# A change to a kernel

A Trainium2 kernel in raw Bass. Each change is traced through the code before it is run; then its result is given, and at the end why.

## The inputs

From the reference program:

~~~python
D_MODEL = 1024
BATCH = 1
SEQ = 512
DEPTH = 1
N_META = 16
BLOCK = 128
LEAD = BLOCK
FOX_HD = 64
FOX_HEADS = D_MODEL // FOX_HD
FOX_W = FOX_HEADS * FOX_HD
RET_HEADS = 4
RET_DK = D_MODEL // (2 * RET_HEADS)
RET_DV = 2 * RET_DK
RET_QK = RET_HEADS * RET_DK
RET_V = RET_HEADS * RET_DV
D_FF = ((8 * D_MODEL // 3 + 127) // 128) * 128
IN_SIZES = (FOX_W, FOX_W, FOX_W, FOX_HEADS, RET_QK, RET_QK, RET_V, RET_V, D_MODEL, D_MODEL)
N_IN = sum(IN_SIZES)
IN_SPLITS = [int(s) for s in np.cumsum(IN_SIZES)[:-1]]
EPS = 1e-6
GN_EPS = 1e-5
ROPE_BASE = 10000.0
FORGET_BIAS_INIT = 3.0
NEG = -1e30
_first_inputs = first_inputs
_narrow_inputs = first_inputs
CHUNK = 64
EPS_2 = 1e-5
N_BRANCH = 2
GMLP_BLOCK = 128
GMLP_WIDTH = 1024
GMLP_GROUPS = 8
GMLP_GDIM = GMLP_WIDTH // GMLP_GROUPS
SSM_INNER = 2 * D_MODEL
SSM_HEAD_DIM = 64
SSM_HEADS = SSM_INNER // SSM_HEAD_DIM
SSM_GROUPS = 4
SSM_HPG = SSM_HEADS // SSM_GROUPS
SSM_STATE = 128
SSM_CONV = 4
SSM_CHUNK = CHUNK
def setup_inputs(seed=0):
    out = dict(first_inputs(seed))
    for name, value in second_inputs(seed + 1).items():
        if name != "x":
            out[name + "_2"] = value
    for name, value in third_inputs(seed + 2).items():
        if name != "x":
            out[name + "_3"] = value
    return out
def setup_inputs(seed=0):
    import zlib
    import numpy as np
    out = dict(_drawn_inputs(seed))
    spreads = {}
    factors = {}
    for name, (base, spread) in spreads.items():
        noise = np.random.default_rng([zlib.crc32(name.encode()), seed]).standard_normal(out[name].shape)
        drawn = base * np.exp(spread * noise) if base else spread * noise
        out[name] = jnp.asarray(drawn.astype(out[name].dtype))
    for name, factor in factors.items():
        out[name] = (out[name] * factor).astype(out[name].dtype)
    return out
~~~

## The kernel

This version passes the check below. Parts that the changes do not touch are left out, as marked.

~~~python
from contextlib import ExitStack
import numpy as np
import concourse.bass as bass
from concourse import mybir
F32 = mybir.dt.float32
ALU = mybir.AluOpType
ACT = mybir.ActivationFunctionType
AX = mybir.AxisListType
P = 128
T = 512
META = 16
TM = T + META
# ... lines 13 to 27 left out
U_SUMS = W_SUMS + 24 * P
# ... lines 29 to 45 left out
class Own:
    def __init__(self, sem):
        self.sem, self.n, self.eng = Signal(sem, 0), 0, None
    def of(self, eng):
        self.eng = eng
        return self
# ... lines 52 to 55 left out
    def wait(self, n=None):
        self.eng.wait_ge(*self.sem(self.n if n is None else n))
# ... lines 58 to 122 left out
class Kernel:
    def __init__(self, nc, ctx):
        self.nc, self.ctx = nc, ctx
        self.sems = Semaphores(nc, ctx, 146)
        self.own_act, self.own_dve, self.own_pool = (Own(ctx.enter_context(nc.semaphore(f"own_{name}"))) for name in ("act", "dve", "pool"))
# ... lines 128 to 137 left out
    def bank(self, b, width=T, rows=P, at=0):
        return self.ps[0:rows, b * T + at:b * T + at + width]
    def wide(self, b, width, rows=P):
        return self.bank(b, rows=rows) if width == T else self.ps[0:rows, b * T:(b + 2) * T].rearrange("p (h n) -> p h n", n=T)[:, :, 0:HALF]
    def sb(self, ctx, name, width, rows=P):
        return ctx.enter_context(self.nc.sbuf_tensor(name, [rows, width], F32))
def split(ap):
    return ap.rearrange("p (h n) -> p h n", n=HALF)
class TileNorm:
    def __init__(self, K, X, U, gain, eps, made, width=T, bank=6):
        self.K, self.X, self.U, self.gain, self.eps, self.made, self.width, self.first_bank = K, X, U, gain, eps, made, width, bank
        self.acc, self.first_r = self.place(SCRATCH), self.place(SCRATCH + 3 * TM)
        self.sq = [self.place(SCRATCH + TM), self.place(SCRATCH + 2 * TM)]
# ... lines 151 to 164 left out
    def square(self, c):
        return self.sq[c % 2] if c else self.acc
    def prime_act(self, act):
        act.activation(self.K.primed[:, :], self.K.ones[:, 0:1], ACT.Ln)
# ... lines 169 to 174 left out
        act.activation(self.u(c), self.x(c), ACT.Copy, scale=self.gain(c)).then_inc(self.unscaled.h, 1)
# ... lines 176 to 194 left out
    def root_act(self, act):
        K, own = self.K, self.K.own_act.of(act)
        r = self.r() if self.width == T else split(self.r())
        act.wait_ge(*self.summed(1))
        own(act.activation(r, K.wide(self.first_bank, self.width), ACT.Ln, scale=1.0 / D, bias=K.eps[self.eps][:, :]))
        own.wait()
        act.activation(r, r, ACT.Exp, scale=-0.5).then_inc(self.rooted.h, 1)
class ScaledNorm(TileNorm):
# ... lines 203 to 207 left out
    def prime_act(self, act):
        act.activation(self.K.primed[:, :], self.K.ones[:, 0:1], ACT.Ln)
# ... lines 210 to 214 left out
        act.activation(self.u(c), self.x(c), ACT.Copy, scale=self.gain(c)).then_inc(self.unscaled.h, 1)
# ... lines 216 to 235 left out
class DoubleNorm(ScaledNorm):
# ... lines 237 to 251 left out
        K = self.K
# ... lines 253 to 259 left out
        act.activation(self.second_square(c), self.x(c), ACT.Square, scale=self.gain(c)).then_inc(self.squared.h, 1)
        if c == 0:
            act.wait_ge(*self.gained(1))
        act.activation(self.u(c), self.x(c), ACT.Copy, scale=self.K.gains[:, c:c + 1]).then_inc(self.unscaled.h, 1)
# ... lines 264 to 282 left out
    def root_act(self, act):
        K, own, r, second = self.K, self.K.own_act.of(act), self.first_r, self.second_r
        act.wait_ge(*self.summed(1))
        own(act.activation(r, K.bank(6), ACT.Ln, scale=1.0 / D, bias=K.eps[self.eps][:, :]))
        own.wait()
        act.activation(second, r, ACT.Exp, scale=-1.0).then_inc(self.rooted.h, 1)
        act.wait_ge(*self.rooted(1))
        act.activation(r, r, ACT.Exp, scale=-0.5).then_inc(self.rooted.h, 1)
        act.wait_ge(*self.weighed(1))
        own(act.activation(second, second, ACT.Ln, scale=1.0 / D, bias=K.eps[self.second_eps][:, :]))
        own.wait()
        act.activation(second, second, ACT.Exp, scale=-0.5).then_inc(self.rooted.h, 1)
    def scale_dve(self, dve, done):
        K, own, first, second = self.K, self.K.own_dve.of(dve), self.first_r, self.second_r
# ... lines 297 to 307 left out
class FeedForward:
    BANK = {1: 6, 2: 0, 6: 1, 3: 2, 4: 3, 5: 4, 7: 5}
    UP_ORDER, DOWN_ORDER = (1, 2, 3, 6, 5, 7, 4), (1, 2, 6, 5, 7, 3, 4)
    def __init__(self, K, X, U, up, down, norm, width=T, conv=None, out=None):
        self.K, self.X, self.U, self.up, self.down, self.norm, self.width, self.conv, self.out = K, X, U, up, down, norm, width, conv, out
# ... lines 313 to 349 left out
        K = self.K
# ... lines 351 to 366 left out
    def sums_pool(self, pool, plan, k):
        K, own = self.K, self.K.own_pool.of(pool)
# ... lines 369 to 382 left out
    def hidden_sums_pool(self, pool, p):
        own = self.K.own_pool.of(pool)
        (b11, b12), (b21, b22) = ([self.hidden(2 * p + j, k) for k in range(2)] for j in range(2))
        t1, t2, t4 = (self.hidden_sum(i, p) for i in range(3))
        pool.wait_ge(*self.products(2 * p + 2))
        own(pool.tensor_tensor(t1, b12, b11, ALU.subtract))
        own.wait()
        own(pool.tensor_tensor(t2, b22, t1, ALU.subtract))
# ... lines 391 to 407 left out
        K, norm, up = self.K, self.norm, self.up
# ... lines 409 to 426 left out
        K, up = self.K, plan is self.up
# ... lines 428 to 546 left out
    def first_dve(self, dve):
        K, norm = self.K, self.norm
# ... lines 549 to 560 left out
        t1, t2, t4 = (by(self.work(U_SUMS + i * KD // 2 * self.H, KD // 2 * self.H), self.H) for i in range(3))
        dve.wait_ge(*norm.scaled(KD))
        dve.tensor_tensor(t1, b12, b11, ALU.subtract).then_inc(self.half_sums.h, 1)
        dve.wait_ge(*self.half_sums(1))
        dve.tensor_tensor(t2, b22, t1, ALU.subtract).then_inc(self.half_sums.h, 1)
# ... lines 566 to 575 left out
    def five_dve(self, dve, j, at):
        own = self.K.own_dve.of(dve)
# ... lines 578 to 591 left out
    def convolve_dve(self, dve, g):
        K, own = self.K, self.K.own_dve.of(dve)
# ... lines 594 to 601 left out
        before = [own(dve.tensor_scalar(acc[ct], raw[ct], weight[ct][0], vector(K, name_b)(channel[ct]), ALU.mult, ALU.add))
                  for ct in range(2)]
# ... lines 604 to 617 left out
    def down_dve(self, dve, j, c):
        own, at, up = self.K.own_dve.of(dve), 2 * c * TM, self.up.groups
# ... lines 620 to 659 left out
class Halves:
# ... lines 661 to 676 left out
    def first_sums(self, eng, own, p, count):
        b11, b12, b21, b22 = (self.tiles(p, count, j, part) for j in range(2) for part in range(2))
        t1, t2, t4 = (by(self.sum(i, p, count), self.H) for i in range(3))
        own(eng.tensor_tensor(t1, b12, b11, ALU.subtract))
        own.wait()
        own(eng.tensor_tensor(t2, b22, t1, ALU.subtract))
# ... lines 683 to 693 left out
class Sevens:
# ... lines 695 to 697 left out
    def __init__(self, K, plans, banks, sums_at, parts_at, made=None, after=None, by_token=(), made_before=0):
        self.K, self.banks, self.sums_at, self.parts_at, self.made, self.made_before = K, banks, sums_at, parts_at, made, made_before
        self.after, self.by_token = after, by_token
# ... lines 701 to 718 left out
    def bank(self, x):
        return by(self.K.bank(self.banks[x]), self.H)
# ... lines 721 to 728 left out
    def sums_pool(self, pool, n, before_last=lambda: None):
        K, own = self.K, self.K.own_pool.of(pool)
# ... lines 731 to 755 left out
    def token_sums_pool(self, pool, n):
        own = self.K.own_pool.of(pool)
# ... lines 758 to 807 left out
        K = self.K
# ... lines 809 to 867 left out
    def five_into_dve(self, dve, j, c22):
        own = self.K.own_dve.of(dve)
# ... lines 870 to 883 left out
    def held_five_dve(self, dve, j):
        own, p = self.K.own_dve.of(dve), self.parts_at
# ... lines 886 to 900 left out
    def residual_dve(self, dve, j, X, tile, at):
        own, first, H = self.K.own_dve.of(dve), tile * TM, self.H
# ... lines 903 to 927 left out
class FirstMixer:
    def __init__(self, K, d, tables, X, U, plans, scratch, norm):
        self.K, self.d, self.tables, self.X, self.U, self.plans, self.scratch, self.norm = K, d, tables, X, U, plans, scratch, norm
        self.V = lambda name: vector(K, name)
# ... lines 932 to 945 left out
    def places(self):
# ... lines 947 to 951 left out
        self.cos, self.sin, self.t1 = A.put(TM), A.put(TM), A.put(TM)
# ... lines 953 to 963 left out
        self.sq, self.rr = self.ga + D, self.ga + D + 2 * TM
# ... lines 965 to 977 left out
    def take_signals(self):
        K = self.K
        self.s = {name: K.sems.take(n) for name, n in dict(
            line_loaded=32, line_cleared=1, line_scaled=1, line_made=2, line_copied=2, line_stored=16,
            loaded=16 * 4, ret_loaded=16 * 4, cleared=1, turned_meta=1,
            zs=1, ups=1, folded=1, exps=1, logs=1, sums=1, cm_masked=1, cm_made=1, cm_copied=1,
# ... lines 984 to 991 left out
        A, S, tb = self.A, self.s, self.tables
# ... lines 993 to 999 left out
        A, S, tb = self.A, self.s, self.tables
# ... lines 1001 to 1038 left out
    def gpsimd(self, pool):
        A, S, U = self.A, self.s, self.U
# ... lines 1041 to 1061 left out
        own, side, outs = self.K.own_pool.of(pool), self.side, self.outs
# ... lines 1063 to 1095 left out
        A, S = self.A, self.s
# ... lines 1097 to 1103 left out
        S = self.s
# ... lines 1105 to 1120 left out
        K, plan = self.K, self.plans["fox_f"]
# ... lines 1122 to 1132 left out
        K, A, S = self.K, self.A, self.s
# ... lines 1134 to 1136 left out
        pe.matmul(K.bank(2, rows=NSA_HEADS), A(self.bucket, NSA_HEADS, rows), A(self.hot + part * T, T, rows), start=True, stop=True)\
          .then_inc(S["line_made"].h, 1)
    def bias_line_dve(self, dve, part):
        K, A, S = self.K, self.A, self.s
# ... lines 1141 to 1143 left out
        K, A, S = self.K, self.A, self.s
# ... lines 1145 to 1158 left out
        K, S, U, plan = self.K, self.s, self.U, self.plans["fox_k"]
# ... lines 1160 to 1176 left out
    def key_square(self, n):
        return self.A(self.sq + (n % 2) * TM, TM)
# ... lines 1179 to 1181 left out
        K, S = self.K, self.s
# ... lines 1183 to 1188 left out
    def query_squares_pe(self, pe, j):
        K, A, S = self.K, self.A, self.s
        pe.wait_ge(*S["squared"](KD + j + 1))
        pe.wait_ge(*S["rooted"](KD + j))
        for i in range(2):
            last = pe.matmul(K.bank(6 + i), K.head_ones[:, :], A(self.sq + i * T, T), start=True, stop=True)
        last.then_inc(S["summed"].h, 1)
    def query_job_pe(self, pe, j):
        S = self.s
# ... lines 1198 to 1216 left out
        K, A, S, plan = self.K, self.A, self.s, self.plans["fox_v"]
# ... lines 1218 to 1243 left out
        K, A, S = self.K, self.A, self.s
# ... lines 1245 to 1280 left out
        A, S = self.A, self.s
# ... lines 1282 to 1294 left out
        K, A, S = self.K, self.A, self.s
# ... lines 1296 to 1307 left out
        K, A, S = self.K, self.A, self.s
# ... lines 1309 to 1317 left out
        K, A, S = self.K, self.A, self.s
# ... lines 1319 to 1322 left out
        A, S = self.A, self.s
# ... lines 1324 to 1330 left out
        K, A, S = self.K, self.A, self.s
# ... lines 1332 to 1373 left out
        S, plan = self.s, self.plans[name]
# ... lines 1375 to 1377 left out
        before = dict(ret_q=0, ret_k=2)[name]
        return plan.done(at // 2) if at % 2 else S["side"](before + at // 2 + 1)
    def channel_tile_pe(self, pe, name, c, src, stride):
        K, S, plan = self.K, self.s, self.plans[name]
# ... lines 1382 to 1393 left out
        K, S, U = self.K, self.s, self.U
# ... lines 1395 to 1440 left out
        S = self.s
# ... lines 1442 to 1455 left out
        K, A, S = self.K, self.A, self.s
# ... lines 1457 to 1502 left out
        S = self.s
# ... lines 1504 to 1518 left out
    def scalar(self, act):
        K, A, S, V = self.K, self.A, self.s, self.V
        own = K.own_act.of(act)
# ... lines 1522 to 1524 left out
        for n in range(KD):
# ... lines 1526 to 1531 left out
            if n == 2:
                act.wait_ge(*S["folded"](1))
                act.activation(A(self.fa, TM, H), A(self.fa, TM, H), ACT.Exp).then_inc(S["exps"].h, 1)
                act.wait_ge(*S["exps"](1))
                act.activation(A(self.fa, TM, H), A(self.fa, TM, H), ACT.Ln, bias=1.0).then_inc(S["logs"].h, 1)
        self.early.one_act(act, 0)
        self.key_root_act(act, own, KD - 1)
        for j in range(4):
            act.wait_ge(*self.early.read_all(j + 1))
            act.wait_ge(*S["summed"](KD + j))
            act.activation(A(self.sq, 2 * T), A(self.q + 2 * j * T, 2 * T), ACT.Square).then_inc(S["squared"].h, 1)
# ... lines 1543 to 1547 left out
            own(act.activation(r, self.query_sums(), ACT.Ln, scale=1.0 / 64, bias=A(self.eps, 1)))
            own.wait()
            act.activation(r, r, ACT.Exp, scale=-0.5).then_inc(S["rooted"].h, 1)
# ... lines 1551 to 1574 left out
    def key_root_act(self, act, own, n):
        S, r = self.s, self.key_inverse(n)
# ... lines 1577 to 1579 left out
        own(act.activation(split(r), self.key_sums(), ACT.Ln, scale=1.0 / 64, bias=self.A(self.eps, 1)))
        own.wait()
        act.activation(r, r, ACT.Exp, scale=-0.5).then_inc(S["rooted"].h, 1)
    def attention_act(self, act):
        K, A, S = self.K, self.A, self.s
# ... lines 1585 to 1587 left out
        for s in range(n + 8):
# ... lines 1589 to 1599 left out
            if s < n:
# ... lines 1601 to 1603 left out
                act.activation(Ls, Ls, ACT.Exp, scale=-1.0, bias=A(self.stat_min + c, 1), accum_out=A(self.stat_sum + c, 1))\
# ... lines 1605 to 1607 left out
            if s >= PAIR_UNITS:
                if rel == 0:
                    mm = A(self.mm + ((p - 1) % 2) * P, P)
                    act.wait_ge(*S["meta_less"](p))
                    act.activation(mm, mm, ACT.Exp, scale=-1.0).then_inc(S["meta_probs"].h, 1)
# ... lines 1613 to 1626 left out
        K, A = self.K, self.A
# ... lines 1628 to 1644 left out
    def retention_act(self, act):
        K, A, S, V = self.K, self.A, self.s, self.V
        ends = self.late_ends(("one", "open"))
        act.wait_ge(*S["ret_loaded"](16 * 4))
        for h in range(RET_HEADS):
# ... lines 1650 to 1659 left out
            act.activation(A(self.rstd, NT), A(self.rstd, NT), ACT.Sqrt).then_inc(S["rooted_ret"].h, 1)
# ... lines 1661 to 1663 left out
        A, S, V, D = self.A, self.s, self.V, self.side
# ... lines 1665 to 1684 left out
    def vector(self, dve):
        K, A, S, V = self.K, self.A, self.s, self.V
        own = K.own_dve.of(dve)
# ... lines 1688 to 1726 left out
        A, S = self.A, self.s
# ... lines 1728 to 1732 left out
        K, A, S = self.K, self.A, self.s
# ... lines 1734 to 1750 left out
        K, A, S = self.K, self.A, self.s
# ... lines 1752 to 1764 left out
        K, A, S = self.K, self.A, self.s
# ... lines 1766 to 1805 left out
        K, A, S = self.K, self.A, self.s
# ... lines 1807 to 1820 left out
        A, S = self.A, self.s
# ... lines 1822 to 1824 left out
    def total_dve(self, dve, own, p):
        A, S = self.A, self.s
# ... lines 1827 to 1833 left out
        dve.reciprocal(total, total).then_inc(S["shared"].h, 1)
    def tail_dve(self, dve, p):
        A, S = self.A, self.s
# ... lines 1837 to 1840 left out
    def rope_dve(self, dve, own, name, h):
        K, A, S = self.K, self.A, self.s
        place = self.place(name, h)
        out, w, n = (A(self.rq + h * T, T), T, h) if name == "ret_q" else (A(self.rk + h * TM, TM), TM, RET_HEADS + h)
        t1, cos, sin = A(self.t1, w), A(self.cos, w), A(self.sin, w)
# ... lines 1846 to 1849 left out
        for e in range(2):
            own(dve.tensor_tensor(t1[half(1 - e)], out[half(e)], sin[half(e)], ALU.mult))
# ... lines 1852 to 1854 left out
        dve.tensor_tensor(out, out, t1, ALU.add).then_inc(S["roped"].h, 1)
    def retention_dve(self, dve, own):
        K, A, S, V = self.K, self.A, self.s, self.V
# ... lines 1858 to 1861 left out
        for h in range(RET_HEADS):
# ... lines 1863 to 1892 left out
            own(dve.reciprocal(rstd, rstd))
# ... lines 1894 to 1907 left out
        S, D = self.s, self.side
# ... lines 1909 to 1929 left out
        A, S, D = self.A, self.s, self.outs
# ... lines 1931 to 1960 left out
class SecondMixer:
# ... lines 1962 to 1966 left out
        self.K, self.d, self.tables, self.X, self.U, self.plans, self.line, self.norm = K, d, tables, X, U, plans, sums, norm
        self.V = lambda name: vector(K, name)
# ... lines 1969 to 1989 left out
    def places(self):
# ... lines 1991 to 2009 left out
        self.zs, self.sq, self.gacc = self.seg, self.ab, self.ab + 2 * T
# ... lines 2011 to 2013 left out
        K = self.K
# ... lines 2015 to 2023 left out
        A, S, tb, d = self.A, self.s, self.tables, self.d
# ... lines 2025 to 2032 left out
        A, S, d = self.A, self.s, self.d
# ... lines 2034 to 2061 left out
        S = self.s
# ... lines 2063 to 2082 left out
        K, S = self.K, self.s
# ... lines 2084 to 2132 left out
        K, S = self.K, self.s
# ... lines 2134 to 2180 left out
        S = self.s
# ... lines 2182 to 2197 left out
        K, A, S = self.K, self.A, self.s
# ... lines 2199 to 2209 left out
        K, A, S = self.K, self.A, self.s
# ... lines 2211 to 2223 left out
        K, A, S = self.K, self.A, self.s
# ... lines 2225 to 2234 left out
        K, A, S = self.K, self.A, self.s
# ... lines 2236 to 2242 left out
        K, A, S = self.K, self.A, self.s
# ... lines 2244 to 2259 left out
        K, A, S = self.K, self.A, self.s
# ... lines 2261 to 2267 left out
        K, A, S = self.K, self.A, self.s
# ... lines 2269 to 2275 left out
        K, A, S = self.K, self.A, self.s
# ... lines 2277 to 2280 left out
    def gpsimd(self, pool):
        A, S = self.A, self.s
        pool.wait_ge(*self.norm.made(KD))
        pool.memset(A(self.eps, 1), 1e-5).then_inc(S["cleared"].h, 1)
        own, D = self.K.own_pool.of(pool), self.dense
# ... lines 2286 to 2334 left out
    def add_square_pool(self, pool, t):
        A, S = self.A, self.s
# ... lines 2337 to 2341 left out
        pool.tensor_tensor(acc, acc, A(self.sq + (t % 2) * T, T), ALU.add).then_inc(S["added"].h, 1)
    def relative_pool(self, pool, j):
        A, S = self.A, self.s
# ... lines 2345 to 2354 left out
        A, S = self.A, self.s
# ... lines 2356 to 2360 left out
    def scalar(self, act):
        K, A, S, V = self.K, self.A, self.s, self.V
        own = K.own_act.of(act)
# ... lines 2364 to 2366 left out
        act.activation(A(self.small + 2, 1, H), A(self.small + 1, 1, H), ACT.Exp).then_inc(S["rates"].h, 1)
        act.wait_ge(*S["folded"](1))
        dt = A(self.dt, T, H)
        own(act.activation(dt, dt, ACT.Exp))
        own.wait()
        act.activation(dt, dt, ACT.Ln, bias=1.0).then_inc(S["logs"].h, 1)
# ... lines 2373 to 2406 left out
        for j in range(12):
            D.one_act(act, j)
            if j == 1:
                rstd = A(self.rstd, NT * GMLP_GROUPS)
                act.wait_ge(*S["measured"](1))
                own(act.activation(rstd, rstd, ACT.Ln, bias=A(self.eps, 1)))
                own.wait()
                act.activation(rstd, rstd, ACT.Exp, scale=-0.5).then_inc(S["rooted_v"].h, 1)
# ... lines 2415 to 2445 left out
    def token_exps_act(self, act):
        A, S = self.A, self.s
        n = NT * SSM_HEADS
        act.wait_ge(*S["by_token"](1))
        act.activation(A(self.dk, n), A(self.dk, n), ACT.Exp)
        act.activation(A(self.end_n, n), A(self.end_n, n), ACT.Exp).then_inc(S["token_exps"].h, 1)
# ... lines 2452 to 2478 left out
        A, S = self.A, self.s
# ... lines 2480 to 2483 left out
    def decays_act(self, act, j):
        A, S = self.A, self.s
        at = (j % 2) * 2 * T
        act.wait_ge(*S["rel"](j + 1))
        act.activation(A(self.seg + at, 2 * T), A(self.seg + at, 2 * T), ACT.Exp).then_inc(S["decays"].h, 1)
        if j > IN_PSUM:
            act.wait_ge(*S["aged"](j))
        act.activation(self.age(j), A(self.ab + at, 2 * T), ACT.Exp).then_inc(S["aged_raw"].h, 1)
# ... lines 2492 to 2499 left out
    def square_act(self, act, t):
        A, S = self.A, self.s
# ... lines 2502 to 2507 left out
        else:
            if t > 2:
                act.wait_ge(*S["added"](self.adds_until(t - 2)))
            out = A(self.sq + (t % 2) * T, T)
# ... lines 2512 to 2515 left out
        A, S = self.A, self.s
# ... lines 2517 to 2526 left out
        A, S = self.A, self.s
# ... lines 2528 to 2532 left out
    def group_root_act(self, act, own, g):
        K, A, S = self.K, self.A, self.s
# ... lines 2535 to 2538 left out
        own(act.activation(r, K.bank(5), ACT.Ln, scale=1.0 / (4 * P), bias=A(self.eps, 1)))
        own.wait()
        act.activation(r, r, ACT.Exp, scale=-0.5).then_inc(S["groot"].h, 1)
    def vector(self, dve):
        K, A, S, V = self.K, self.A, self.s, self.V
        own = K.own_dve.of(dve)
# ... lines 2545 to 2645 left out
        A, S = self.A, self.s
# ... lines 2647 to 2689 left out
        K, A, S = self.K, self.A, self.s
# ... lines 2691 to 2694 left out
        own(dve.tensor_tensor(z, K.bank(4, rows=SSM_HEADS), self.norm.r()[H], ALU.mult))
# ... lines 2696 to 2713 left out
        K, A, S = self.K, self.A, self.s
# ... lines 2715 to 2723 left out
        acc, bank = self.A(self.bt + place * T, T), self.bank_of(place)
# ... lines 2725 to 2735 left out
        K, A, S = self.K, self.A, self.s
# ... lines 2737 to 2841 left out
class ThirdMixer:
# ... lines 2843 to 2859 left out
        self.out_side = ApartHalves(K.work, WORK, self.mixed, T, K.work, lambda i, p: self.rr + i * 2 * T + p * HALF_BANK)
    def places(self):
        A = self.A = Arena(self.K.work, WORK)
        self.mixed = A.put(KD * T)
        self.r, self.k, self.v = (A.put(4 * T) for _ in range(3))
        self.low, self.glow = A.put(T), A.put(T)
        self.bonus = A.put(4 * T)
        self.ar = A.put(8 * T)
        self.bias = A.put(7 * 2 * T)
        self.w1, self.kv2, self.win = self.bias, self.bias + 4096, self.bias + 5120
        self.ks = self.bias + NSA_HEADS * BIAS_W
        self.q = A.put(4 * T)
        self.vv = A.put(2 * T + HEAD)
        self.L, self.pt = A.put(3 * T), A.put(2 * T)
        self.lc, self.ptc = A.put(8 * CW), A.put(2 * P)
        self.kc, self.vbd = A.put(2 * CW), A.put(8 * HEAD)
        self.hid_k, self.hid_v = A.put(2 * CMP), A.put(8 * CW)
        self.w2, self.b2k, self.b2v = A.put(2 * HEAD), A.put(HEAD), A.put(HEAD)
        self.kx = A.put(3 * HEAD)
        self.gates, self.gw, self.seen = A.put(NT * GATE_W), A.put(HALF_BANK + GATE_W), A.put(1)
        self.ms, self.kms, self.ngain = A.put(48), A.put(1), A.put(3)
        self.stat_min, self.stat_sum = A.put(64), A.put(64)
        self.tail, self.cmp_stat = A.put(8), A.put(24)
        self.tmp = A.put(T)
        self.q_raw, self.k_raw, self.kv_raw = self.mixed, self.mixed + 4 * T, self.r
        self.sq_q, self.sq_k = self.L, self.mixed + 6 * T
        rest = self.mixed + 4 * T
        wide = (A.put(T),)
        self.pts, self.Ls = (self.pt, self.pt + T, rest, rest + T, *wide), (self.L, self.L + T, self.L + 2 * T, rest + 2 * T)
        self.lcs = (self.lc, rest + 3 * T, rest + 3 * T + 8 * CW, self.tmp)
        self.f = [self.mixed + i * T for i in range(4)] + [self.L + i * T for i in range(5)] + [rest + i * T for i in range(4)]
        nsa_top = A.top
        A.top = self.bias + (-self.bias) % P
        self.si, self.rr = A.put(8 * T), A.put(8 * T)
        self.an, self.vn = A.put(4 * T), A.put(4 * T)
        A.top = max(A.top, nsa_top)
        self.starts, self.lora, self.centre = A.put(T), A.put(T), A.put(P)
        self.masks = self.tmp
        self.ends = A.put(RWKV_TILES * CHUNKS)
        self.eps = A.put(1)
        self.st = self.mixed + 4 * T
        self.be, self.ce = (self.low, self.lora), (self.starts, self.hid_k)
        self.g2 = self.k
        self.bn, self.cn = 0, 4 * T
    def take_signals(self):
        K = self.K
        self.s = {name: K.sems.take(n) for name, n in dict(
            const_a=16 * 4, const_b=16 * 6, bias_landed=16 * P // LINES, lora_landed=16 * 2, scan_landed=16,
            cleared=1, k_cleared=1, mix_weights=1,
            kv_laid=1, kv_scaled=2, windows=4, q_done=3, q_squared=4, q_means=1, q_rooted=1, q_scaled=4, q_turned=4, q_ready=4,
            k_done=2, kv_copied=4, k_means=1, k_rooted=1, k_scaled=1, k_turned=2, k_ready=2, gates_read=2,
# ... lines 2911 to 2917 stand in the diff
    def take_scan_signals(self):
        K = self.K
        self.z = {name: K.sems.take(n) for name, n in dict(
            g2_landed=16, be_ready=4, v_turned=4, v_copied=4, bca_turned=4, bca_copied=4, scb=4, scb_masked=4, st_masked=4, ab_copied=4, rk_masked=4, scc=4, scc_masked=4,
            inv1=4, w0=4, w0_copied=4, l1=4, l1_copied=4, l2=4, l2_copied=4, l2_grown=4, l3=4, l3_copied=4, l3_grown=4, l4=4, l4_grown=4,
            m1=4, m1_copied=4, x16=4, m2=4, m2_grown=4, m3=4, m3_copied=4, x32=4, m4=4, m4_grown=4, gu=4, gu_copied=4,
            mt_copied=4, qt=4, qt_ready=4, fed=4, chained=24, state=28, y_started=4, y_done=4, y_copied=4,
            mean=4, squared=4, var=4, inverse=4, lifted=4, logged=2, gate=4, gate_copied=4,
            scaled=4, shifted=4, out=4, out_even=2, halves_early=1, halves_late=1).items()}
        self.made = K.sems.take(KD)
    def early_sync(self, sp):
        A, S, d, tb = self.A, self.s, self.d, self.tables
        sp.wait_ge(*self.norm.made(KD))
        sp.dma_start(A(self.gw, HALF_BANK + GATE_W), d["w_in_3"][0][(KD - 1) * P:KD * P, 1024:1024 + HALF_BANK + GATE_W])\
            .then_inc(S["const_a"].h, 16)
        for i in range(2):
            sp.dma_start(by(A(self.w1 + i * KK * P, KK * P), P), d["cmp_w1_3"][0][i].rearrange("(k p) m -> p k m", p=P))\
                .then_inc(S["const_a"].h, 16)
        sp.dma_start(A(self.seen, 1), tb["cmp_seen"]).then_inc(S["const_a"].h, 16)
        for at, src in ((self.w2, d["cmp_w2_3"][0][0]), (self.w2 + HEAD, d["cmp_w2_3"][0][1])):
            sp.dma_start(A(at, HEAD), src).then_inc(S["const_b"].h, 16)
        for at, i in ((self.b2k, 0), (self.b2v, 1)):
            sp.dma_start(A(at, HEAD), d["cmp_b2_3"][0][i, 0:HEAD].partition_broadcast(P)).then_inc(S["const_b"].h, 16)
        sp.dma_start(A(self.starts, T), tb["starts64"]).then_inc(S["const_b"].h, 16)
        sp.dma_start(A(self.centre, P), tb["head_centre"]).then_inc(S["const_b"].h, 16)
        sp.dma_start(A(self.lora, T, half(0)), d["w2_3"][0]).then_inc(S["lora_landed"].h, 16)
        sp.dma_start(A(self.lora, T, half(1)), d["a2_3"][0]).then_inc(S["lora_landed"].h, 16)
    def sync(self, sp):
        A, S, Z, d, tb = self.A, self.s, self.z, self.d, self.tables
        self.weights(sp, "nsa_in")
        self.weights(sp, "nsa_last")
        sp.wait_ge(*S["hidden"](1))
        for p in range(0, P, LINES):
            shifted = bass.AP(self.scratch.tensor, P - 1 - p, [[2 * T - 1, LINES], [2 * T * LINES, NSA_HEADS], [1, BIAS_W]])
            sp.dma_start(by(A(self.bias, NSA_HEADS * BIAS_W, slice(p, p + LINES)), BIAS_W), shifted).then_inc(S["bias_landed"].h, 16)
        self.weights(sp, "rwkv_in")
        self.weights(sp, "rwkv_rest")
        self.weights(sp, "w_out3")
        sp.wait_ge(*S["rw_ready"](2 * RWKV_SEVENS))
        sp.dma_start(self.tokens_of_x(), by(self.store, T)).then_inc(S["x_back"].h, 16)
        sp.wait_ge(*S["y_copied"](4))
        sp.dma_start(A(self.masks, 8 * HEAD), tb["chunk_masks"]).then_inc(S["scan_landed"].h, 16)
        sp.wait_ge(*Z["qt_ready"](4))
        sp.wait_ge(*Z["mt_copied"](4))
        sp.dma_start(A(self.g2, T), d["g2_3"][0]).then_inc(Z["g2_landed"].h, 16)
        self.weights(sp, "w_out3_last")
    def weights(self, sp, name):
        self.K.stream.run(sp, self.plans[name])
    def tokens_of_x(self):
        return by(self.X[:, 0:KD * TM], TM)[:, :, 0:T]
    def gpsimd(self, pool):
# ... lines 2969 to 2976 left out
        own, D = self.K.own_pool.of(pool), self.inputs
# ... lines 2978 to 2986 left out
        for t in range(RWKV_TILES):
            f = self.feature_buffers(t)
            pool.wait_ge(*S["summed_w"](t + 1))
            pool.tensor_tensor(f["sg"], f["cl"], f["sg"], ALU.subtract).then_inc(S["ex_ready"].h, 1)
            pool.wait_ge(*S["kk_ready"](t + 1))
            pool.tensor_tensor(f["ma"], f["a"], f["kk"], ALU.mult).then_inc(S["ma_ready"].h, 1)
            pool.wait_ge(*S["exps"](t + 1))
# ... lines 2994 to 3007 left out
    def feature_buffers(self, t):
        at = [self.A(x, T) for x in self.f]
        odd = t % 2
        return dict(sg=at[9 if odd else 0], a=at[10 if odd else 1], sq=at[11 if odd else 2], cl=at[12 if odd else 3],
                    kk=at[4], ma=at[5], k2=at[6], t1=at[7], e_pos=at[8])
# ... lines 3013 to 3175 left out
    def lora_pe(self, pe, t):
        K, A, S = self.K, self.A, self.s
        f = self.lora + t * P
        if t == 0:
            pe.wait_ge(*S["low_ready"](1))
            pe.wait_ge(*S["lora_landed"](16 * 2))
            pe.wait_ge(*S["k_ready"](2))
        else:
            pe.wait_ge(*S["lora_read"](t))
        pe.matmul(K.bank(0), A(f, P, half(0)), A(self.low, T, half(0)), start=True, stop=True)
        pe.matmul(K.bank(1), A(f, P, half(1)), A(self.low, T, half(1)), start=True, stop=True).then_inc(S["lora_done"].h, 1)
    def kk_sum_pe(self, pe, t):
        K, S = self.K, self.s
        pe.wait_ge(*S["kk_squared"](t + 1))
# ... lines 3190 to 3193 left out
        else:
            pe.wait_ge(*S["kk_rooted"](1))
        pe.matmul(K.bank(3), K.head_ones[:, :], self.feature_buffers(t)["sq"], start=True, stop=True).then_inc(S["kk_summed"].h, 1)
    def bonus_pe(self, pe, t):
        K, S = self.K, self.s
        pe.wait_ge(*S["t1_ready"](t + 1))
        if t < RWKV_TILES - 1:
            pe.wait_ge(*S["kk_rooted"](t + 2))
        else:
            pe.wait_ge(*S["bonus_copied"](t))
        pe.matmul(K.bank(3), K.head_ones[:, :], self.feature_buffers(t)["t1"], start=True, stop=True)\
            .then_inc(S["bonus_summed"].h, 1)
# ... lines 3206 to 3215 left out
    def attention_pe(self, pe):
# ... lines 3217 to 3223 left out
        for s in range(n + 5):
            if s < n:
                i, _, j, g, br = units[s]
                pe.wait_ge(*(S["scaled"](s - 1) if s > 1 else S["lora_read"](4)))
# ... lines 3228 to 3243 left out
    def weigh_four_pe(self, pe, units, four):
# ... lines 3245 to 3248 left out
        elif four == 8:
            pe.wait_ge(*S["kk_rooted"](4))
# ... lines 3251 to 3279 left out
    def scalar(self, act):
# ... lines 3281 to 3305 left out
        act.activation(A(self.ms, 32), A(self.ms, 32), ACT.Sqrt).then_inc(S["q_rooted"].h, 1)
        act.wait_ge(*S["k_means"](1))
        act.activation(A(self.ms + 32, 16), A(self.ms + 32, 16), ACT.Sqrt).then_inc(S["k_rooted"].h, 1)
# ... lines 3309 to 3318 left out
        act.activation(A(self.low, T, half(0)), A(self.low, T, half(0)), ACT.Tanh).then_inc(S["low_ready"].h, 1)
        act.activation(A(self.glow, T), A(self.glow, T), ACT.Sigmoid).then_inc(S["low_ready"].h, 1)
# ... lines 3321 to 3346 left out
        act.activation(A(self.kms, 1, slice(0, 2 * CMP)), A(self.kms, 1, slice(0, 2 * CMP)), ACT.Sqrt).then_inc(S["kc_rooted"].h, 1)
        self.square_kk_act(act, 1)
        self.lora_act(act, 1)
        self.inputs.one_act(act, 3)
        self.rwkv_stay_act(act, 3)
        self.root_kk_act(act, 1)
        self.exps_act(act, 1)
        act.wait_ge(*S["kc_turned"](1))
        for g in range(NSA_GROUPS):
            act.activation(A(self.kc + g * CW, CMP, half(g)), K.ps[half(g), 2 * T + 256 + g * CMP:2 * T + 256 + (g + 1) * CMP], ACT.Copy,
                           scale=A(self.ngain, 1, half(g))).then_inc(S["kc_ready"].h, 1)
        self.bonus_act(act, 0)
        self.square_kk_act(act, 2)
        self.lora_act(act, 2)
        self.inputs.one_act(act, 4)
        self.rwkv_stay_act(act, 4)
        self.root_kk_act(act, 2)
        self.exps_act(act, 2)
        self.bonus_act(act, 1)
        self.square_kk_act(act, 3)
        self.lora_act(act, 3)
        self.rwkv_stay_act(act, 5)
        self.root_kk_act(act, 3)
        self.exps_act(act, 3)
        self.bonus_act(act, 2)
        self.rwkv_stay_act(act, 6)
        self.bonus_act(act, 3)
        self.attention_act(act)
        self.scan_act(act)
    def rwkv_stay_act(self, act, k):
        K, A, S = self.K, self.A, self.s
        for n in (2 * k, 2 * k + 1):
            tile = RWKV_ORDER[n]
            act.wait_ge(*self.rwkv_done(n))
            act.activation(A(self.r + tile * T, T), self.rwkv_raw(n), ACT.Copy, scale=self.V("rwkv_mix")(RWKV_IN + tile))\
                .then_inc(S["rw_stay"].h, 1)
    def lora_act(self, act, t):
        K, S, V, f = self.K, self.s, self.V, self.feature_buffers(t)
        act.wait_ge(*S["lora_done"](t + 1))
        if t == 0:
            act.wait_ge(*S["q_turned"](4))
        elif t == 1:
            act.wait_ge(*S["k_turned"](2))
        else:
            act.wait_ge(*S["features"](t - 1))
            act.wait_ge(*S["ma_ready"](t - 1))
        act.activation(f["sg"], K.bank(0), ACT.Sigmoid, bias=V("w0_3")(t))
        act.activation(f["a"], K.bank(1), ACT.Sigmoid, bias=V("a0_3")(t)).then_inc(S["lora_read"].h, 1)
    def square_kk_act(self, act, t):
        S, f = self.s, self.feature_buffers(t)
        act.wait_ge(*S["rw_ready"](RWKV_ORDER.index(4 + t) + 1))
        if t > 1:
            act.wait_ge(*S["kk_ready"](t - 1))
# ... lines 3400 to 3407 stand in the diff
        if t:
            act.wait_ge(*S["r_ready"](t))
            act.wait_ge(*S["features"](t))
        act.activation(f["e_pos"], f["cl"], ACT.Exp, scale=-E_HALF)
        act.wait_ge(*S["ex_ready"](t + 1))
        act.activation(f["sg"], f["sg"], ACT.Exp, scale=-E_HALF)
        act.activation(f["cl"], f["cl"], ACT.Exp, scale=E_HALF).then_inc(S["exps"].h, 1)
    def bonus_act(self, act, t):
        S = self.s
        act.wait_ge(*S["bonus_summed"](t + 1))
        act.activation(self.A(self.bonus + t * T, T), self.K.bank(3), ACT.Copy).then_inc(S["bonus_copied"].h, 1)
    def attention_act(self, act):
        K, A, S = self.K, self.A, self.s
        units = self.units()
        n = len(units)
        for s in range(n + 3):
            if s >= 3:
                u = s - 3
                i = units[u][0]
                act.wait_ge(*S["turned"](u + 1))
                if u > 4:
                    act.wait_ge(*S["weighed"]((u - 5) // 4 + 1))
                act.activation(A(self.pts[u % 5], (i + 1) * P), K.bank(2 + u % 2, (i + 1) * P), ACT.Copy).then_inc(S["copied"].h, 1)
            if s < n:
                i = units[s][0]
                Ls = A(self.Ls[s % 4], (i + 1) * P)
                act.wait_ge(*S["scaled"](s + 1))
                act.activation(Ls, Ls, ACT.Exp, scale=-1.0, bias=A(self.stat_min + s, 1), accum_out=A(self.stat_sum + s, 1))\
                    .then_inc(S["probs"].h, 1)
            step, x = s % 16, s // 16
            if s < n and step == 5:
                act.wait_ge(*S["c_biased"](x + 1))
                seen = by(A(self.lcs[x], 8 * CW), CW)[:, :, 0:8 * self.TILES[x] + 7]
                act.activation(seen, seen, ACT.Exp, scale=-SCALE).then_inc(S["c_probs"].h, 1)
            if s < n and step == 10:
                act.wait_ge(*S["c_turned"](x + 1))
                if x:
                    act.wait_ge(*S["c_weighed"](x))
                act.activation(A(self.ptc, 2 * P), K.bank(6, 2 * P, P, 2 * P), ACT.Copy).then_inc(S["c_copied"].h, 1)
            if s == 38:
                for x in range(2):
                    self.copy_y_act(act, x)
        for x in range(2, NT):
            self.copy_y_act(act, x)
    def copy_y_act(self, act, x):
        K, A, S = self.K, self.A, self.s
        i = self.TILES[x]
        act.wait_ge(*S["weighed"](8 * (x // 2) + 8))
        act.wait_ge(*S["c_weighed"](x + 1))
        act.activation(A.blocks(self.mixed + i * P, NT, T, P), by(K.bank(self.y_bank_of(i)), P), ACT.Copy).then_inc(S["y_copied"].h, 1)
    def vector(self, dve):
        K, A, S, V = self.K, self.A, self.s, self.V
        own = K.own_dve.of(dve)
# ... lines 3461 to 3488 left out
        own(dve.reciprocal(A(self.ms, 32), A(self.ms, 32)))
# ... lines 3490 to 3496 left out
        own(dve.reciprocal(A(self.ms + 32, 16), A(self.ms + 32, 16)))
# ... lines 3498 to 3514 left out
        self.features_dve(dve, own, 3)
        self.rwkv_shift_dve(dve, 6)
        self.attention_dve(dve, own)
        self.scan_dve(dve)
    def rwkv_shift_dve(self, dve, k):
        K, A, S = self.K, self.A, self.s
        if k < RWKV_SEVENS:
            D, H, raw = self.inputs, HALF_BANK, self.raws
            if k:
                dve.wait_ge(*S["rw_ready"](2 * k))
            D.three_into_dve(dve, k, A(raw, H))
            D.five_into_dve(dve, k, A(raw + 3 * H, H))
            D.all_into_dve(dve, k, by(A(raw + H, 2 * H), H))
        for n in (2 * k, 2 * k + 1):
            tile = RWKV_ORDER[n]
            dve.wait_ge(*S["rw_stay"](n + 1))
            moved = A(self.r + tile * T + 1, T - 1)
            dve.scalar_tensor_tensor(out=moved, in0=self.rwkv_raw(n)[:, 0:T - 1], scalar=self.V("rwkv_mix")(tile), in1=moved,
                                     op0=ALU.mult, op1=ALU.add).then_inc(S["rw_ready"].h, 1)
    def compressed_keys_dve(self, dve, own):
        K, A, S = self.K, self.A, self.s
        rows = slice(0, 2 * CMP)
        x, ms = A(self.kx, HEAD, rows), A(self.kms, 1, rows)
        dve.wait_ge(*S["second"](1))
        own(dve.tensor_tensor(x, K.bank(2, HEAD, 2 * CMP), A(self.b2k, HEAD, rows), ALU.add))
        for g in range(NSA_GROUPS):
            for rep in range(4):
                part = slice(32 * rep, 32 * rep + 32)
                dve.tensor_tensor(A(self.vbd + g * 256 + rep * HEAD, HEAD, part), K.ps[part, 2 * T + (1 + g) * HEAD:2 * T + (2 + g) * HEAD],
                                  A(self.b2v, HEAD, part), ALU.add).then_inc(S["vbd_ready"].h, 1)
        own.wait()
        own(dve.tensor_tensor_reduce(out=A(self.kx + HEAD, HEAD, rows), in0=x, in1=x, scale=1.0, scalar=0.0, op0=ALU.mult, op1=ALU.add,
                                     accum_out=ms))
        own.wait()
        dve.tensor_scalar(ms, ms, 1.0 / HEAD, 1e-6, ALU.mult, ALU.add).then_inc(S["kc_means"].h, 1)
    def scale_compressed_dve(self, dve, own):
        A, S = self.A, self.s
        rows = slice(0, 2 * CMP)
        x, twice, ms = A(self.kx, HEAD, rows), A(self.kx + HEAD, 2 * HEAD, rows), A(self.kms, 1, rows)
        dve.wait_ge(*S["kc_rooted"](1))
        own(dve.reciprocal(ms, ms))
        own.wait()
        dve.tensor_scalar(by(twice, HEAD), same(x, 2), ms, None, ALU.mult).then_inc(S["kc_scaled"].h, 1)
    def features_dve(self, dve, own, t):
        A, S, V, f = self.A, self.s, self.V, self.feature_buffers(t)
        r, k = A(self.r + t * T, T), A(self.k + t * T, T)
        dve.wait_ge(*S["lora_read"](t + 1))
        dve.wait_ge(*S["const_b"](16 * 6))
        if t > 1:
            dve.wait_ge(*S["r_ready"](t - 1))
        dve.tensor_tensor_scan(f["cl"], A(self.starts, T), f["sg"], 0.0, ALU.mult, ALU.add).then_inc(S["summed_w"].h, 1)
        if t:
            dve.wait_ge(*S["ma_ready"](t))
            dve.wait_ge(*S["r_ready"](t))
# ... lines 3569 to 3584 stand in the diff
                                 op1=ALU.mult)
        dve.tensor_tensor(k, f["k2"], f["cl"], ALU.mult)
        dve.tensor_copy(A(self.ends + t * CHUNKS, CHUNKS), f["e_pos"][:, CHUNK - 1:T:CHUNK])
        dve.wait_ge(*S["ma_ready"](t + 1))
        dve.wait_ge(*S["r_ready"](t + 1))
        dve.wait_ge(*S["t1_ready"](t + 1))
        dve.tensor_tensor(r, f["ma"], f["cl"], ALU.mult).then_inc(S["features"].h, 1)
    def attention_dve(self, dve, own):
        K, A, S = self.K, self.A, self.s
        units = self.units()
        n = len(units)
        dve.wait_ge(*S["bias_landed"](16 * P // LINES))
        dve.wait_ge(*S["features"](4))
        dve.wait_ge(*S["gates_read"](2))
        dve.wait_ge(*S["c_cleared"](1))
        for s in range(n + 1):
            if s < n:
                i, _, j, g, br = units[s]
                w = (i + 1) * P
                dve.wait_ge(*S["scored"](s + 1))
                if s > 3:
                    dve.wait_ge(*S["turned"](s - 3))
                dve.tensor_tensor_reduce(out=A(self.Ls[s % 4], w), in0=K.bank(s % 2, w),
                                         in1=A(self.bias + (g * 4 + j) * BIAS_W + (3 - i) * P, w), scale=SCALE, scalar=BIG,
                                         op0=ALU.add, op1=ALU.min, accum_out=A(self.stat_min + s, 1)).then_inc(S["scaled"].h, 1)
            if s:
                u = s - 1
                i, _, j, g, br = units[u]
                probs = A(self.Ls[u % 4], (i + 1) * P)
                dve.wait_ge(*S["probs"](u + 1))
                own(dve.reciprocal(A(self.tail + u % 2, 1), A(self.stat_sum + u, 1)))
                own.wait()
                dve.tensor_scalar(probs, probs, A(self.tail + u % 2, 1), A(self.gates + i * GATE_W + 3 * (4 * g + j) + 1 + br, 1),
                                  ALU.mult, ALU.mult).then_inc(S["weighted"].h, 1)
            step, x = s % 16, s // 16
            if s < n and step == 4:
                self.compressed_scores_dve(dve, own, x)
            if s < n and step == 7:
                self.compressed_share_dve(dve, own, x)
    def compressed_scores_dve(self, dve, own, x):
        K, A, S = self.K, self.A, self.s
        i, seen = self.TILES[x], 8 * self.TILES[x] + 7
        lc = by(A(self.lcs[x], 8 * CW), CW)[:, :, 0:seen]
        low = A(self.cmp_stat, 8)
        first = 3 * P - i * P + CMP_BLOCK - 1
        bias = by(A(self.bias, NSA_HEADS * BIAS_W), BIAS_W)[:, :, first:first + CMP_STRIDE * (seen - 1) + 1:CMP_STRIDE]
        scores = K.bank(6, 8 * CW).rearrange("p (j g n) -> p g j n", g=NSA_GROUPS, n=CW)[:, :, :, 0:seen]
        dve.wait_ge(*S["c_scored"](x + 1))
        if x:
            dve.wait_ge(*S["c_turned"](x))
        own(dve.tensor_tensor(lc.rearrange("p (g j) n -> p g j n", g=NSA_GROUPS), scores,
# ... lines 3636 to 3640 left out
    def compressed_share_dve(self, dve, own, x):
# ... lines 3642 to 3648 left out
        own(dve.reciprocal(total, total))
# ... lines 3650 to 3657 left out
    def scan_pool(self, pool):
# ... lines 3659 to 3687 left out
        own = self.K.own_pool.of(pool)
# ... lines 3689 to 4001 left out
    def scan_act(self, act):
# ... lines 4003 to 4066 left out
        for pair in range(2):
            act.wait_ge(*Z["var"](2 * pair + 2))
            act.activation(A(self.si + 2 * pair * T, 2 * T), K.ps[:, 6 * T:8 * T], ACT.Ln, scale=1.0 / HEAD, bias=A(self.eps, 1))\
               .then_inc(Z["logged"].h, 1)
            act.wait_ge(*Z["logged"](pair + 1))
            for t in (2 * pair, 2 * pair + 1):
                act.activation(self.scale(t), self.scale(t), ACT.Exp, scale=-0.5).then_inc(Z["inverse"].h, 1)
# ... lines 4074 to 4081 left out
    def scan_dve(self, dve):
# ... lines 4083 to 4165 left out
        own = K.own_dve.of(dve)
# ... lines 4167 to 4183 left out
VECTORS = [(name, name) for name in (
    "norm_ffn1", "norm_mix", "norm_ffn2", "ret_gn", "b_gate", "fox_q_norm", "fox_k_norm", "mix_norm_w_2", "gate_bias_2", "ssm_conv_b_2",
    "ssm_norm_w_2", "ffn_norm_w_2", "ffn_conv_b_2", "final_norm_w_2", "ssm_conv_w_2", "ffn_conv_w_2", "norm1_g_3", "norm2_g_3",
    "conv_b_3", "w0_3", "a0_3", "k_k_3", "k_a_3", "ln_x_w_3", "ln_x_b_3", "r_k_3")] \
# ... lines 4188 to 4414 left out
~~~

## The check

Each version is built for the chip and then run in the instruction-level simulator with its race detector on. The run must end, and the outputs must be finite and agree with the reference within bounds. A version can fail by a data race, a semaphore race, a deadlock, NaN or inf, wrong values, a read of memory that it has not written, or a refusal by the build. The simulator fills memory that was never written with NaN and refuses most reads of bytes that still belong to an earlier tile.

## Change 1, to the kernel above

~~~diff
--- before.py
+++ after.py
@@ -2911,7 +2911,7 @@
             hidden=1, hidden_copied=1, hidden_turned=1, activated=2, second=1, kc_means=1, kc_rooted=1, kc_scaled=1, kc_turned=1, kc_ready=2, vbd_ready=8,
             rw_done=7 - RWKV_SEVENS, rw_stay=14, rw_ready=14,
             x_stored=16, x_back=16, u_summed=2,
-            low_ready=2, lora_done=4, lora_read=4, kk_squared=4, kk_summed=4, kk_rooted=4, summed_w=4, ex_ready=4, exps=4,
+            low_ready=2, lora_done=4, lora_read=4, kk_squared=4, kk_summed=4, kk_guarded=4, kk_rooted=4, summed_w=4, ex_ready=4, exps=4,
             kk_ready=4, ma_ready=4, r_ready=4, features=4, t1_ready=4, bonus_summed=4, bonus_copied=4, bonus_ready=4,
             scored=64, scaled=64, probs=64, weighted=64, turned=64, copied=64, weighed=16, y_copied=4,
             c_scored=4, c_biased=4, c_probs=4, c_weighted=4, c_turned=4, c_copied=4, c_weighed=4, c_cleared=1).items()}
@@ -3400,8 +3400,11 @@
         act.activation(f["sq"], self.A(self.k + t * T, T), ACT.Square, scale=self.V("k_k_3")(t)).then_inc(S["kk_squared"].h, 1)
     def root_kk_act(self, act, t):
         S, f = self.s, self.feature_buffers(t)
-        act.wait_ge(*S["kk_summed"](t + 1))
-        act.activation(f["sq"], self.K.bank(3), ACT.Sqrt).then_inc(S["kk_rooted"].h, 1)
+        own = self.K.own_act.of(act)
+        act.wait_ge(*S["kk_guarded"](t + 1))
+        own(act.activation(f["sq"], f["sq"], ACT.Ln))
+        own.wait()
+        act.activation(f["sq"], f["sq"], ACT.Exp, scale=-0.5).then_inc(S["kk_rooted"].h, 1)
     def exps_act(self, act, t):
         S, f = self.s, self.feature_buffers(t)
         act.wait_ge(*S["summed_w"](t + 1))
@@ -3569,16 +3572,16 @@
             dve.wait_ge(*S["bonus_summed"](t))
             dve.wait_ge(*S["features"](t))
         own(dve.tensor_scalar(f["k2"], f["a"], -1.0, V("k_a_3")(t), ALU.add, ALU.mult))
+        dve.wait_ge(*S["kk_summed"](t + 1))
+        dve.tensor_scalar(f["sq"], self.K.bank(3), 1e-24, None, ALU.max).then_inc(S["kk_guarded"].h, 1)
+        own.wait()
+        own(dve.scalar_tensor_tensor(out=f["k2"], in0=f["k2"], scalar=1.0, in1=k, op0=ALU.add, op1=ALU.mult))
+        own.wait()
+        dve.scalar_tensor_tensor(out=f["t1"], in0=r, scalar=V("r_k_3")(t), in1=f["k2"], op0=ALU.mult, op1=ALU.mult)\
+           .then_inc(S["t1_ready"].h, 1)
         dve.wait_ge(*S["kk_rooted"](t + 1))
-        own(dve.tensor_scalar(f["sq"], f["sq"], 1e-12, None, ALU.max))
-        own.wait()
-        own(dve.reciprocal(f["sq"], f["sq"]))
-        own(dve.scalar_tensor_tensor(out=f["k2"], in0=f["k2"], scalar=1.0, in1=k, op0=ALU.add, op1=ALU.mult))
-        own.wait()
         dve.scalar_tensor_tensor(out=f["kk"], in0=k, scalar=V("k_k_3")(t), in1=f["sq"], op0=ALU.mult, op1=ALU.mult)\
            .then_inc(S["kk_ready"].h, 1)
-        dve.scalar_tensor_tensor(out=f["t1"], in0=r, scalar=V("r_k_3")(t), in1=f["k2"], op0=ALU.mult, op1=ALU.mult)\
-           .then_inc(S["t1_ready"].h, 1)
         dve.wait_ge(*S["kk_ready"](t + 1))
         dve.wait_ge(*S["exps"](t + 1))
         dve.scalar_tensor_tensor(out=self.chunks_of(t, 0), in0=by(f["kk"], CHUNK), scalar=-1.0, in1=by(f["sg"], CHUNK), op0=ALU.mult,
~~~

### Trace

1. Hunks in order.
- Hunk 1 (`take_signals`): adds the signal `kk_guarded=4`.
- Hunk 2 (`root_kk_act`): the wait moves from `kk_summed(t+1)` to `kk_guarded(t+1)`. The `Sqrt` from `K.bank(3)` into `f["sq"]` becomes `Ln` in place on `f["sq"]`, `own.wait()`, then `Exp` with `scale=-0.5` in place, which increments `kk_rooted`. ScalarE no longer reads bank 3 here.
- Hunk 3 (`features_dve`): VectorE waits `kk_summed(t+1)`, reads `K.bank(3)`, writes `max(.,1e-24)` into `f["sq"]` and increments `kk_guarded`. The old max and reciprocal go. The `k2` update and the `t1` product (`t1_ready`) move above the wait on `kk_rooted(t+1)`. The `kk` product stays below it.

2. The new read of bank 3 against the matmul that fills it. `kk_sum_pe` increments `kk_summed` on the matmul itself, and VectorE waits `kk_summed(t+1)` before the read. The operand is one PSUM tensor input, fp32, 128 × 512, with an SBUF output, which is legal on VectorE. The write into `f["sq"]` overwrites the matmul's moving operand, but that matmul has completed by the same wait. Closed.

3. The new read of bank 3 against the next TensorE write. Bank 3 has two printed writers: `kk_sum_pe` and `bonus_pe`.
- `kk_sum_pe`, printed branch: `pe.wait_ge(*S["kk_rooted"](1))`. `kk_rooted(1)` now follows `kk_guarded(1)`, which is the completion of the read for t=0. The other branches stand in lines 3190 to 3193, left out.
- `bonus_pe(t)`, t<3: waits `t1_ready(t+1)` and `kk_rooted(t+2)`. For t=0 this is `kk_rooted(2)`, after `kk_guarded(2)`, so the sums of tile 1 are read before bonus 0 overwrites them. For t=2, `kk_rooted(4)` covers the read of tile 3. For t=3, `bonus_copied(3)` follows bonus 2, which followed `kk_rooted(4)`.
- `weigh_four_pe` at `four == 8` waits `kk_rooted(4)`, which still implies the last read.
The implied use of the bank is kk0, kk1, b0, kk2, b1, kk3, b2, b3, and each printed guard on `kk_rooted` still covers the reader through one more semaphore hop.

4. Can VectorE's read meet ScalarE's `bonus_act` read of bank 3? The Trainium skill, PSUM — Partial Sum Buffer, states that two engines on one bank and quadrant collide even when both only read. Before the change both readers were on ScalarE. Read t=2 follows `kk_summed(3)`. The matmul kk2 overwrites bonus 0's sums, so correct values already need it to follow `bonus_copied(1)`; on ScalarE `bonus_act(0)` stands before `square_kk_act(2)`, and the explicit guard would be in the left-out lines 3190 to 3193. `bonus_act(1)` waits `bonus_summed(2)`, after `kk_rooted(3)`, after `kk_guarded(3)`. So read t lies between matmul kk t and the next bonus matmul, and no ScalarE read falls in that window.

5. Deadlock on the new cycle. ScalarE's `root_kk_act(t)` now needs VectorE to reach the guard in `features_dve(t)`. What does VectorE wait on before it?
- `lora_read(t+1)`: `lora_act(t)` stands before `root_kk_act(t)` for t=1, 2, 3.
- `r_ready(t)`, `ma_ready(t)`, `features(t)`: products of tile t-1, needing `exps(t)`, and `exps_act(t-1)` precedes `root_kk_act(t)`.
- `dve.wait_ge(*S["bonus_summed"](t))`, the context line at the head of hunk 3, under `if t:` and above the `k2` line, hence above the guard.

6. The `bonus_summed(t)` wait, run by hand. For t=1, VectorE waits `bonus_summed(1)`. That increment comes from `bonus_pe(0)`, whose lines are `pe.wait_ge(*S["t1_ready"](t + 1))` and, since 0 < 3, `pe.wait_ge(*S["kk_rooted"](t + 2))`, that is `kk_rooted(2)`. `kk_rooted` reaches 2 in `root_kk_act(act, 1)`. In the passing code that call waited only on `kk_summed(2)` from TensorE, so it completed without VectorE, and bonus 0 could run. After the change it waits `kk_guarded(2)`.

7. Who raises `kk_guarded` to 2? The only increment is the `tensor_scalar` in `features_dve`, one per call. The call for t=0 raises it to 1. The call for t=1 raises it to 2, and that instruction stands after `dve.wait_ge(*S["bonus_summed"](t))` in VectorE's stream. The chain at t=1:
- VectorE: waits `bonus_summed` ≥ 1, value 0.
- TensorE, `bonus_pe(0)`: waits `kk_rooted` ≥ 2, value 1.
- ScalarE, `root_kk_act(1)`: waits `kk_guarded` ≥ 2, value 1.
- `kk_guarded` 2 is issued by VectorE only past its wait.
The cycle is closed.

8. Does the wait really apply at t=1? The lines read `if t:` then `ma_ready(t)`, `r_ready(t)` ending at line 3568, and the hunk starts at 3569 with `bonus_summed(t)` and `features(t)` at the same 12-space indentation. No other condition intervenes. It guards the single buffer `t1=at[7]`, which bonus t-1 reads. `RWKV_TILES` is 4 by the counts (`kk_rooted=4`, `features_dve(dve, own, 3)` last), so `t < RWKV_TILES - 1` holds at t=0. No other printed line increments `bonus_summed` or `kk_rooted`. The hang is independent of timing, and t=2 and t=3 have the same shape but are never reached.

9. Is anything met earlier, in tile 0? At t=0 the `if t:` block is skipped. The sequence is `k2`, guard, `own.wait()`, `k2` update, `own.wait()`, `t1`. Each read of `k2` follows an `own.wait()`. The `kk` product reads `f["sq"]` after `kk_rooted(1)`. On ScalarE `Ln` follows `kk_guarded(1)` and `Exp` follows `own.wait()`. The `k2` update reads `k` and `t1` reads `r`; in the old order these reads came after `kk_rooted(t+1)`, which implied `rw_ready` for the `k` tile through `square_kk_act`. The wait on `kk_summed(t+1)` implies the same through `kk_squared`. Apart from column 0, `r` and `k` are last written by VectorE in `rwkv_shift_dve`; `RWKV_ORDER` is left out, so the order for `r` cannot be counted; `rwkv_stay_act` placed before ScalarE's root instruction at t=0 is in left-out lines. No certain earlier fault shows.

10. Values. `exp(-0.5·ln(max(s,1e-24)))` equals `1/max(sqrt(s),1e-12)`. At the floor, ln is about -55.3 and the result 1e12, finite in fp32. The arithmetic matches the old form.

11. Build. One more signal with 4 counts is drawn from `Semaphores(nc, ctx, 146)`. The body of `take` is left out, so the room left cannot be counted. No SBUF is added. `Ln` without a bias and `Exp` with an immediate scale are ordinary ScalarE operands.

12. Weighing. The bank 3 accesses are ordered (steps 2 to 4) and the values agree (step 10). A refusal over semaphores is possible but rests on unseen lines. The cycle of step 7 rests on printed lines alone and occurs on every schedule at the second tile: VectorE waits for `bonus_summed(1)`, TensorE for `kk_rooted(2)`, ScalarE for `kk_guarded(2)`. The forecast is a deadlock.

Verdict before the run: it deadlocks (chance of passing: 3 in 100).

### Result

The version deadlocked.

~~~text
DeadlockException: Deadlock detected!
simulate(): machine quiescent with 20 timeline(s) still parked — deadlock:
  core 0 I-12345: parked on SemWait { wait: SyncWait { sync_type: semaphore, id: 151, ant_name: Some("stage_signal_51"), wait_mode: sem_ge_imm, wait_value: Some(7), wait_reg: None }, receive_overhead_ns: 29 }
  core 0 I-18005: parked on SemWait { wait: SyncWait { sync_type: semaphore, id: 150, ant_name: Some("stage_signal_50"), wait_mode: sem_ge_imm, wait_value: Some(7), wait_reg: None }, receive_overhead_ns: 8 }
  core 0 I-23061: parked on SemWait { wait: SyncWait { sync_type: semaphore, id: 160, ant_name: Some("stage_signal_60"), wait_mode: sem_ge_imm, wait_value: Some(29), wait_reg: None }, receive_overhead_ns: 11 }
  core 0 I-2863: parked on SemWait { wait: SyncWait { sync_type: semaphore, id: 155, ant_name: Some("stage_signal_55"), wait_mode: sem_ge_imm, wait_value: Some(19), wait_reg: None }, receive_overhead_ns: 35 }
[cut]
~~~

## Trying a fix

Step 7 found this cycle. The parked signals 50, 51 and 60 are spaced like `kk_guarded`, `kk_rooted` and `bonus_summed` in `take_signals`, and 55 like `kk_ready`, so they are likely these, with counts offset by earlier use. The guard must precede the wait on `bonus_summed(t)`.

~~~diff
--- before.py
+++ after.py
@@ -3570,9 +3570,10 @@
             dve.wait_ge(*S["ma_ready"](t))
             dve.wait_ge(*S["r_ready"](t))
+        dve.wait_ge(*S["kk_summed"](t + 1))
+        dve.tensor_scalar(f["sq"], self.K.bank(3), 1e-24, None, ALU.max).then_inc(S["kk_guarded"].h, 1)
+        if t:
             dve.wait_ge(*S["bonus_summed"](t))
             dve.wait_ge(*S["features"](t))
         own(dve.tensor_scalar(f["k2"], f["a"], -1.0, V("k_a_3")(t), ALU.add, ALU.mult))
-        dve.wait_ge(*S["kk_summed"](t + 1))
-        dve.tensor_scalar(f["sq"], self.K.bank(3), 1e-24, None, ALU.max).then_inc(S["kk_guarded"].h, 1)
         own.wait()
         own(dve.scalar_tensor_tensor(out=f["k2"], in0=f["k2"], scalar=1.0, in1=k, op0=ALU.add, op1=ALU.mult))
~~~

VectorE now raises `kk_guarded(t+1)` before it waits for `bonus_summed(t)`, so `kk_rooted(t+1)` no longer depends on bonus t-1. The guard needs only `kk_summed(t+1)`, whose matmul must already precede that bonus, and it writes the `sq` buffer of its own parity, which tile t-1 does not use. The remaining risks lie in left-out lines: the VectorE order before tile 0, the guards in `kk_sum_pe`, and signals shifted by the added one. They look small. Chance of passing: 85 in 100.

The patched version passed the check.

The run confirms that, with the guard above the `bonus_summed(t)` wait, the build, race detector and values pass; it was not run on a chip. The patch cures the cycle and gives up only the first `k2` product's place ahead of the `kk_summed(t+1)` wait. The guard's operands need only `kk_summed(t+1)`, but in VectorE's stream it still stands below the waits on `lora_read(t+1)`, `const_b` and, for t > 0, `ma_ready(t)` and `r_ready(t)`. The mapping of the parked signals is inferred from their spacing, since the body of `take` and the earlier use of the signals are left out.

## Why change 1 failed

The rule comes from the code: an increment must not stand below a wait in its own stream that another engine can meet only after that increment. In the passing kernel VectorE and TensorE had the same two waits, but `root_kk_act` waited on `kk_summed` from TensorE, so ScalarE reached `kk_rooted` 2 without any VectorE instruction below the wait on `bonus_summed(1)`.

The cycle consists of explicit waits that no timing can meet, so a chip would hang as well (not run); the Trainium skill, Debugging Trainium Hangs, lists unsatisfiable semaphore waits as a cause of hangs.

The trace in hindsight. Steps 6 and 7 decided it, and step 8 named `t1=at[7]` as what the wait on `bonus_summed(t)` protects; in the patched version that wait still stands above the write of `f["t1"]`. One detail of step 5 is false: `ma_ready(t)` does not need `exps(t)`, since the GpSimd loop raises it after its wait on `kk_ready` and above its wait on `exps` for that tile. Step 6 says too much with "completed without VectorE": `square_kk_act(1)`, which stands before `root_kk_act(1)`, waits for `rw_ready`, and VectorE raises that signal. What holds is that nothing below VectorE's wait on `bonus_summed(1)` was needed. The forecast did not rest on either detail.

Steps 3, 4, 9 and 11 rested partly on left-out lines. The result settles step 11: the build accepted the extra signal. The patched version keeps the bank 3 read, the `t1` product above the wait on `kk_rooted(t+1)` and the `Ln`/`Exp` form, so the race detector and the value check accept what steps 3, 4, 9 and 10 left open or argued, in the simulator only. The trace named no second fault, and the run of the patched version showed none.

To carry over. When a change routes one engine's step through a new signal from a second engine, list every wait that stands above the new increment in the second engine's stream and follow each back at every loop trip where a guard first applies, such as the second trip for `if t:`. A wait that protects one buffer must stand above that buffer's write, and it need not stand above an increment that another engine needs first.
